# A change to a kernel

A Trainium2 kernel in raw Bass. Each change is traced through the code before it is run; then its result is given, and at the end why.

## The inputs

From the reference program:

~~~python
D_MODEL = 1024
BATCH = 1
SEQ = 256
DEPTH = 1
HEAD_DIM = 64
GDN_HEADS = 6
GDN_CONV = 4
GDN_CHUNK = 64
GDN_WIDTH = GDN_HEADS * HEAD_DIM
NSA_HEADS = 6
NSA_KV_HEADS = 2
NSA_GROUP = NSA_HEADS // NSA_KV_HEADS
NSA_WIDTH = NSA_HEADS * HEAD_DIM
NSA_KV_WIDTH = NSA_KV_HEADS * HEAD_DIM
CMP_LEN = 32
CMP_STRIDE = 16
CMP_HIDDEN = 256
SEL_BLOCK = 64
SEL_TOPK = 16
WINDOW = 512
Q_BLOCK = 128
FORCED_SCORE = 1e4
POOL_WINDOWS = (2, 4, 8, 16)
POOL_GROUP_DIM = 64
POOL_WIDTH = 4 * POOL_GROUP_DIM
D_MIX = GDN_WIDTH + NSA_WIDTH + POOL_WIDTH
IN_SPLITS = (3 * GDN_WIDTH, GDN_WIDTH, GDN_HEADS, GDN_HEADS, NSA_WIDTH, 6 * NSA_KV_WIDTH, 3 * NSA_HEADS, POOL_WIDTH)
D_IN = 3 * GDN_WIDTH + GDN_WIDTH + GDN_HEADS + GDN_HEADS + NSA_WIDTH + 6 * NSA_KV_WIDTH + 3 * NSA_HEADS + POOL_WIDTH
D_FF = 4 * D_MODEL
EPS = 1e-6
CHUNK = 64
FOX_HEADS = 8
FOX_HEAD_DIM = 64
FOX_WIDTH = FOX_HEADS * FOX_HEAD_DIM
DIFF_HEADS = 4
DIFF_HEAD_DIM = 64
DIFF_V_DIM = 2 * DIFF_HEAD_DIM
def setup_inputs(seed=0):
    out = dict(first_inputs(seed))
    for name, value in second_inputs(seed + 1).items():
        if name != "x":
            out[name + "_2"] = value
    return out
def setup_inputs(seed=0):
    import zlib
    import numpy as np
    out = dict(_drawn_inputs(seed))
    spreads = {}
    factors = {'norm_mix': 2.941,
     'gdn_norm': 5.953,
     'nsa_q_norm': 8.0,
     'nsa_k_norm': 8.0,
     'g_mix_2': 4.197,
     'lam_q1_2': 8.0,
     'lam_k1_2': 6.343,
     'lam_q2_2': 3.446,
     'lam_k2_2': 2.944,
     'g_subln_2': 4.478,
     'g_moe_2': 5.411,
     'b_group_2': 4.885,
     'b_expert_2': 6.787,
     'g_final_2': 5.639}
    for name, (base, spread) in spreads.items():
        noise = np.random.default_rng([zlib.crc32(name.encode()), seed]).standard_normal(out[name].shape)
        drawn = base * np.exp(spread * noise) if base else spread * noise
        out[name] = __import__('jax').numpy.asarray(drawn.astype(out[name].dtype))
    for name, factor in factors.items():
        out[name] = (out[name] * factor).astype(out[name].dtype)
    return out
~~~

## The kernel

This version passes the check below. Parts that the changes do not touch are left out, as marked.

~~~python
from contextlib import ExitStack
import numpy as np
# ... lines 3 to 8 stand in the diff
AX = mybir.AxisListType.X
P = 128
T = 256
NT = T // P
D = 1024
KD = D // P
# ... lines 15 to 17 left out
GH = 6
CHUNK = 64
NCH = T // CHUNK
GW = GH * HD
# ... lines 22 to 24 left out
NKV = 2
# ... lines 26 to 28 left out
CM = CMP_LEN * HD // P
POOLS = (2, 4, 8, 16)
FF = 4096
FT = FF // P
FOX = 8
DIF = 4
# ... lines 35 to 41 left out
CONSTS = {}
# ... lines 43 to 58 left out
        at, w = CONSTS[name]
# ... lines 60 to 95 left out
VEC = {}
# ... lines 97 to 99 left out
    VEC[_name] = (_at, _w)
    _at += _w
NVEC = _at
ROWS = {}
# ... lines 104 to 114 left out
GFIRST = {k: min(i for i, g in enumerate(GROUPS) if g[0] == k) for k in ("nsa", "fox", "dif")}
GLAST = {k: max(i for i, g in enumerate(GROUPS) if g[0] == k) + 1 for k in ("nsa", "fox", "dif")}
def attention_tasks(kind):
    first, last = GFIRST[kind], GLAST[kind]
# ... lines 119 to 125 left out
TASKS = [("vec",)]
# ... lines 127 to 148 left out
for _n in range(NCH):
    TASKS += [("wS", _n), ("qS", _n)]
    if _n < NCH - 1:
        TASKS.append(("kV", _n))
# ... lines 153 to 159 stand in the diff
TASKS += [("hT", 2, i) for i in range(4)]
# ... lines 161 to 166 left out
TASKS += [("foxY", i) for i in range(4)]
# ... lines 168 to 174 stand in the diff
BANKS = 8
WIN_COLS = [(0, 512), (512, 1024), (1024, 1536), (1536, 1932), (1932, 2444), (2444, 2700), (2700, 2974)]
WIN_LAST = [("qkv", 1), ("qkv", 3), ("z", 1), ("baq", 1), ("kv4", 1), ("kvw", 1), ("gu", 1)]
# ... lines 178 to 180 left out
UNITS = [(("win", i), WIN_LAST[i]) for i in range(7)]
# ... lines 182 to 185 left out
UNITS += [(("win2", i), W2_COLS[i][2]) for i in range(10)]
# ... lines 187 to 192 stand in the diff
        sems = {}
        def sb(name, shape, dt=F32):
            return ctx.enter_context(nc.sbuf_tensor(name, shape, dt))
        def sem(name):
            if name not in sems:
# ... lines 198 to 206 stand in the diff
        vT = sb("vT", [P, NVEC])
# ... lines 208 to 211 left out
        w_ff = sb("w_ff", [P, KD, FOX])
# ... lines 213 to 219 stand in the diff
            v = arena[:, at:at + n]
            if len(dims) == 2:
                v = v.rearrange("p (a b) -> p a b", b=dims[1])
            elif len(dims) == 3:
                v = v.rearrange("p (a b c) -> p a b c", b=dims[1], c=dims[2])
            elif len(dims) == 4:
                v = v.rearrange("p (a b c d) -> p a b c d", b=dims[1], c=dims[2], d=dims[3])
            return v
        used = [0]
        def tiny(*dims):
            n = int(np.prod(dims))
            at = used[0]
# ... lines 232 to 239 left out
        def const(name):
            at, w = CONSTS[name]
            return cst[:, at:at + w]
        def vec(name, i):
            return vT[:, VEC[name][0] + i:VEC[name][0] + i + 1]
        def row(name):
            at, w = ROWS[name]
# ... lines 247 to 253 left out
        alibi = bias_c[:, :].rearrange("p (h n) -> p h n", h=DIF)
# ... lines 255 to 260 stand in the diff
        nsa_qr = cut(6912, NT, NH * HD)
# ... lines 262 to 300 left out
        g_state = cut(14592, 3, P)
# ... lines 302 to 309 stand in the diff
        dqT = cut(11776, 2 * DIF, T)
        dkT = cut(13824, DIF, T)
        fv = cut(14848, NT, FOX * HD)
        dv = cut(15872, NT, 2 * DIF * HD)
# ... lines 314 to 318 left out
        oaT = cut(10752, 4, T)
# ... lines 320 to 325 stand in the diff
        act = cut(7168, 512)
# ... lines 327 to 348 left out
        ba, beta, g_log, g_t1, g_t2 = tiny(NT, 2 * GH), tiny(12), tiny(12), tiny(12), tiny(12)
# ... lines 350 to 362 left out
        def filled(eng, *task):
            eng.wait_ge(sem("psum_full"), TASK[task] + 1)
            return bank[TASK[task] % BANKS]
        def emptied(*task):
            return sem(f"bank_free{TASK[task] % BANKS}")
        def taken(eng, *task):
            eng.wait_ge(emptied(*task), TASK[task] // BANKS + 1)
        class Chain:
            def __init__(self, eng, name):
                self.eng, self.sem, self.n = eng, sem(name), 0
            def __call__(self, ins):
                self.n += 1
                ins.then_inc(self.sem, 1)
# ... lines 376 to 388 stand in the diff
                lo, hi = WIN_COLS[name[1]]
                return a["w_in"][0][:, lo:hi].rearrange("(k p) n -> p k n", p=P)
            if kind == "cmp1":
                return a["cmp_w1"][0, name[1]].rearrange("(k p) n -> p k n", p=P)
            if kind == "wout":
                return a["w_out"][0][:, name[1] * 512:(name[1] + 1) * 512].rearrange("(k p) n -> p k n", p=P)
            if kind == "w1":
                return a["w_ffn1"][0][:, name[1] * 512:(name[1] + 1) * 512].rearrange("(k p) n -> p k n", p=P)
            if kind == "w2":
                return a["w_ffn2"][0][name[1] * 512:(name[1] + 1) * 512, :].rearrange("(k p) n -> p k n", p=P)
            if kind == "win2":
                lo, hi = W2_COLS[name[1]][:2]
                return a["w_in_2"][0][:, lo:hi].rearrange("(k p) n -> p k n", p=P)
            if kind == "pa":
                return a["w_pa_2"][0].rearrange("(k p) n -> p k n", p=P)
            if kind == "pb":
                return a["w_pb_2"][0].rearrange("(k p) n -> p k n", p=P)
            return a["w_o_2"][0][:, name[1] * 512:(name[1] + 1) * 512].rearrange("(k p) n -> p k n", p=P)
# ... lines 407 to 413 stand in the diff
        block = ctx.enter_context(nc.Block())
        @block.sync
# ... lines 416 to 428 stand in the diff
                sp.dma_start(expert_view(k), src).then_inc(sem(f"landed{eslot[k]}"), 16)
# ... lines 430 to 437 stand in the diff
                    slot_free(k, it)
                    expert_unit(k, it)
            sp.wait_ge(sem("passes_known"), 1)
# ... lines 441 to 454 left out
        def _(pe):
# ... lines 456 to 463 left out
            def full(mm):
                mm.then_inc(sem("psum_full"), 1)
# ... lines 466 to 468 left out
            def turn_rows(stage):
                for i in range(4):
                    b = empty("hT", stage, i)
                    if i == 0:
                        pe.wait_ge(sem("xn_ready"), NT * (stage + 1))
# ... lines 474 to 478 left out
# ... lines 479 to 504 stand in the diff
            pe.wait_ge(sem("vrow_in"), 16 * len(VEC))
# ... lines 506 to 518 stand in the diff
# ... lines 519 to 743 left out
            for n in range(NCH):
                t, lo = n // 2, (n % 2) * CHUNK
# ... lines 746 to 774 left out
            for t in range(NT):
# ... lines 776 to 779 left out
# ... lines 780 to 803 stand in the diff
                                mm.then_inc(sem("w2_used"), 1)
            turn_rows(2)
# ... lines 806 to 828 stand in the diff
# ... lines 829 to 856 left out
# ... lines 857 to 871 stand in the diff
# ... lines 872 to 940 left out
        def _(dve):
            v = Chain(dve, "dve_own")
            TT, TS, STT, RED, CP = (nc.vector.tensor_tensor, nc.vector.tensor_scalar,
                                    nc.vector.scalar_tensor_tensor, nc.vector.tensor_reduce, nc.vector.tensor_copy)
            def normalize(stage):
                for t in range(NT):
# ... lines 947 to 950 left out
                    else:
                        v(ins)
                        v.own()
# ... lines 954 to 968 stand in the diff
                v.own()
                v(nc.vector.reciprocal(ap, ap))
            def add_to_x(*task):
# ... lines 972 to 974 left out
                TT(o, b[:, :], o, ALU.add).then_inc(emptied(*task), 1)
# ... lines 976 to 983 stand in the diff
                for s in range(1, CONV):
                    for j in range(n):
# ... lines 986 to 988 left out
                        if s == CONV - 1 and j == n - 1:
                            ins.then_inc(emptied("qkv", i), 1)
# ... lines 991 to 996 stand in the diff
            v.own()
            STT(g_t1, g_x, -1.0, g_x, ALU.mult, ALU.max).then_inc(sem("softplus_in"), 1)
# ... lines 999 to 1001 left out
            dve.wait_ge(sem("softplus_ln"), 1)
# ... lines 1003 to 1176 left out
            for lev in range(6):
                for bt in range(3):
                    u = slice(4 * bt, 4 * bt + 4)
                    b = filled(dve, "invP", lev, bt)[:, :].rearrange("p (u n) -> p u n", n=P)
                    TT(inv_p[:, u, :], b, over(invmask[:, lev, :], 4), ALU.mult).then_inc(emptied("invP", lev, bt), 1)
                for bt in range(3):
                    u = slice(4 * bt, 4 * bt + 4)
                    for name, m in ((("invQ", inv_d),) if lev < 5 else ()) + (("invR", inv_t),):
                        b = filled(dve, name, lev, bt)[:, :].rearrange("p (u n) -> p u n", n=P)
# ... lines 1186 to 1191 stand in the diff
                taken(dve, "u", t)
                TT(g_vn[r, t, :], g_u[r, t, :], b[r, 0:GW], ALU.subtract).then_inc(emptied("wS", n), 1)
# ... lines 1194 to 1217 left out
            v(TT(o12, o12, wide(go_rs, HD), ALU.mult))
# ... lines 1219 to 1232 stand in the diff
            for i in range(2):
# ... lines 1234 to 1237 left out
            v(STT(lam, lam_s[:, 1:2], -LAM0, lam_s[:, 0:1], ALU.add, ALU.subtract))
# ... lines 1239 to 1244 stand in the diff
            taken(dve, "ff")
            STT(f_t, f_x, -1.0, f_x, ALU.mult, ALU.max).then_inc(sem("softplus_in"), 1)
            dve.wait_ge(sem("softplus_ln"), 2)
            STT(f_log, f_x, 0.0, f_t, ALU.min, ALU.subtract).then_inc(sem("f_log_ready"), 1)
            def take_heads(name, dst, scale):
                dve.wait_ge(sem("zero_q"), 1)
                for i in range(2):
                    b = filled(dve, name, i)[:, :].rearrange("p (a b) -> p a b", b=T)
                    for hh in range(2):
                        r = slice(hh * HD, (hh + 1) * HD)
# ... lines 1255 to 1266 stand in the diff
                CP(dif_o[:, 4 * t:4 * t + 4, :].rearrange("p a b -> p (a b)"), filled(dve, "difO", t)[:, :])\
# ... lines 1268 to 1273 left out
            dve.wait_ge(sem("d_rs_ready"), 1)
# ... lines 1275 to 1298 stand in the diff
            TT(logit, b[:, 0:NT * W].rearrange("p (t n) -> p t n", t=NT), over(rows[:, at:at + W], NT), ALU.add)\
# ... lines 1300 to 1390 left out
        def _(act):
            c = Chain(act, "act_own")
            ACTV, CPY = nc.scalar.activation, ACT.Copy
            act.dma_start(cst[:, :], consts).then_inc(sem("const_in"), 16)
# ... lines 1395 to 1403 left out
                act.dma_start(vrow[at:at + w, :], src).then_inc(sem("vrow_in"), 16)
            for name, (at, w) in ROWS.items():
                src = {"a_log": a["a_log"][0], "dt_bias": a["dt_bias"][0], "gdn_norm": a["gdn_norm"][0],
# ... lines 1407 to 1418 left out
            at = 1536
# ... lines 1420 to 1425 left out
            def rms(stage, junk):
                for t in range(NT):
                    if 1 <= stage <= 3:
                        taken(act, ("mix", "ff2", "wo")[stage - 1], t, 1)
                    c(ACTV(junk[:, t, :], x_sb[:, t, :], ACT.Square, accum_out=ssx[:, stage, t:t + 1]))
# ... lines 1431 to 1453 stand in the diff
                    ins = ACTV(conv[:, f, :], b[:, j * T:(j + 1) * T], CPY, scale=vec("conv_w", (CONV - 1) * QF + f))
# ... lines 1455 to 1459 left out
            for t in range(NT):
                ACTV(z_silu[:, t, :], filled(act, "z", t)[:, 0:GW], ACT.Silu).then_inc(emptied("z", t), 1)
            for i in range(5):
                taken(act, "qkv", i)
                s = conv[:, 2 * i:2 * i + (2 if i < 4 else 1), :]
# ... lines 1465 to 1470 stand in the diff
                c(ACTV(beta[:, t * GH:(t + 1) * GH], b[:, 0:GH], ACT.Exp, scale=-1.0))
                if t == 1:
                    act.wait_ge(sem("rows_in"), 16 * len(ROWS))
                    ACTV(ealog, row("a_log"), ACT.Exp).then_inc(sem("small_exp"), 1)
                for j in range(NKV):
                    q = b[:, 2 * GH + j * NG * HD:2 * GH + (j + 1) * NG * HD].rearrange("p (g d) -> p g d", d=HD)
# ... lines 1477 to 1492 stand in the diff
                copy_out(nsa_v[:, t, 1, :], b[:, 2 * HD:4 * HD], "kvw", t)
            for t in range(NT):
                b = filled(act, "gu", t)
# ... lines 1496 to 1501 stand in the diff
# ... lines 1502 to 1523 left out
            def exps(g):
# ... lines 1525 to 1531 left out
                for i in range(n):
                    ins = ACTV(pr[:, i * W:(i + 1) * W], sc[:, i * W:(i + 1) * W], ACT.Exp,
                               bias=nmx[:, g % 2, i:i + 1], accum_out=esum[:, g % 2, i:i + 1])
# ... lines 1535 to 1556 left out
            last = b[:, 24:24 + NCH * GH].rearrange("p (n q two) -> p n q two", q=3, two=2)
# ... lines 1558 to 1568 left out
            def tile3(*task):
                return filled(act, *task)[:, 0:GW].rearrange("p (j n) -> p j n", n=P)
# ... lines 1571 to 1573 left out
            for t in range(NT):
                b = tile3("gT", "q", t)
                for hh in range(2):
                    r = slice(hh * HD, (hh + 1) * HD)
                    ins = ACTV(g_kbqT[r, hh::2, 1, t * P:(t + 1) * P], b[r, :, :], CPY)
# ... lines 1579 to 1584 stand in the diff
# ... lines 1585 to 1587 left out
# ... lines 1588 to 1637 stand in the diff
            ACTV(e21, e21, ACT.Exp).then_inc(sem("route_exp"), 1)
# ... lines 1639 to 1657 left out
        def _(pool):
            GT = nc.gpsimd.tensor_tensor
# ... lines 1660 to 1665 left out
            pool.wait_ge(sem("const_in"), 16)
# ... lines 1667 to 1671 left out
            GT(decay, decay, over(const("le_chunk"), 12), ALU.mult).then_inc(sem("decay_ready"), 1)
# ... lines 1673 to 1675 left out
# ... lines 1676 to 1682 stand in the diff
# ... lines 1683 to 1713 left out
~~~

## The check

Each version is built for the chip and then run in the instruction-level simulator with its race detector on. The run must end, and the outputs must be finite and agree with the reference within bounds. A version can fail by a data race, a semaphore race, a deadlock, NaN or inf, wrong values, a read of memory that it has not written, or a refusal by the build. The simulator fills memory that was never written with NaN and refuses most reads of bytes that still belong to an earlier tile.

## Change 1, to the kernel above

~~~diff
--- before.py
+++ after.py
@@ -3,6 +3,7 @@
 import concourse.bass as bass
 from concourse import mybir
 F32 = mybir.dt.float32
+F32R = mybir.dt.float32r
 I32 = mybir.dt.int32
 ALU = mybir.AluOpType
 ACT = mybir.ActivationFunctionType
@@ -153,7 +154,7 @@
     if _n % 2 == 1:
         TASKS.append(("o", _n // 2))
 TASKS += [("gdnY", t) for t in range(NT)]
-TASKS += [("mix", t, h) for t in range(NT) for h in range(2)]
+TASKS += [("mix", t, h) for h in range(2) for t in range(NT)]
 TASKS += [("hT", 1, i) for i in range(4)]
 TASKS += [("ff1", i) for i in range(FT // 2)]
 TASKS += [("ff2", t, h) for t in range(NT) for h in range(2)]
@@ -168,7 +169,7 @@
 TASKS += attention_tasks("dif")
 TASKS += [("difO", t) for t in range(NT)] + [("difT", t) for t in range(NT)]
 TASKS += [("pa", i) for i in range(4)] + [("pb", i) for i in range(4)]
-TASKS += [("wo", t, h) for t in range(NT) for h in range(2)]
+TASKS += [("wo", t, h) for h in range(2) for t in range(NT)]
 TASKS += [("hT", 3, i) for i in range(4)]
 TASKS += [("route",), ("rank",), ("count",)]
 TASK = {name: i for i, name in enumerate(TASKS)}
@@ -187,6 +188,10 @@
 UNITS += [(("pa",), ("pa", 3)), (("pb",), ("pb", 3))]
 UNITS += [(("wo2", h), ("wo", 1, h)) for h in range(2)]
 UNIT = {name: i for i, (name, _) in enumerate(UNITS)}
+SPLITS = [name for name, _ in UNITS if name[0] != "cmp1"]
+SPLIT = {name: i for i, name in enumerate(SPLITS)}
+PARTS = 4
+RAW = 2
 SLOTS = 6
 def mixer_block_kernel(nc, a, consts, band_c, alibi_c, out):
     with ExitStack() as ctx:
@@ -198,9 +203,16 @@
                 sems[name] = ctx.enter_context(nc.semaphore(name))
             return sems[name]
         bank = [ctx.enter_context(nc.psum_tensor(f"bank{i}", [P, 512], F32)) for i in range(BANKS)]
-        ring = sb("ring", [P, SLOTS, 4096])
+        twins = {}
+        def two_types(name, shape):
+            with nc.sbuf_tensor(name + "_r", shape, F32R) as twin:
+                twins[name] = twin
+            return sb(name, shape)
+        def rounded(ap):
+            return bass.AP(tensor=twins[ap.tensor.name], offset=ap.offset, ap=ap.ap)
+        ring = two_types("ring", [P, SLOTS, 4096])
         x_sb = sb("x_sb", [P, NT, D])
-        yT = sb("yT", [P, KD, T])
+        yT = two_types("yT", [P, KD, T])
         cst = sb("cst", [P, NCONST])
         bias_c = sb("bias_c", [P, NBAND])
         vrow = sb("vrow", [NVEC, P])
@@ -213,7 +225,7 @@
         w_route = sb("w_route", [P, KD, NGRP + EXPERTS])
         passes = sb("passes", [1, 1], I32)
         AR = 19968
-        arena = sb("arena", [P, AR])
+        arena = two_types("arena", [P, AR])
         def cut(at, *dims):
             n = int(np.prod(dims))
             assert at + n <= AR
@@ -255,6 +267,8 @@
         invmask = const("invmask").rearrange("p (l n) -> p l n", l=6)
         xn = cut(0, NT, D)
         hT = cut(2048, KD, T)
+        hT_lo = [cut(15360, KD, T), yT[:, :, :], yT[:, :, :]]
+        y_lo = cut(16896, KD, T)
         conv = cut(4608, QF, T)
         z_silu = cut(19200, NT, GW)
         nsa_q = cut(6912, NT, NG * NKV, HD)
@@ -302,8 +316,11 @@
         g_upd = cut(14976, 3, P)
         g_osq = cut(15360, NT, GW)
         g_y = cut(16128, NT, GW)
-        ff_hT = cut(4608, FT, T)
-        ff_r = cut(12800, 2, 512)
+        ff_r = cut(0, 2, 512)
+        ff_main, ff_rest = cut(4096, FT - 2, T), cut(1024, 2, T)
+        ff_lo = cut(11776, FT, T)
+        def ff_hi(k, n=1):
+            return ff_main[:, k:k + n, :] if k < FT - 2 else ff_rest[:, k - FT + 2:k - FT + 2 + n, :]
         gates = cut(4608, 16, T)
         fqT = cut(8704, FOX, T)
         fkT = cut(10752, FOX // 2, T)
@@ -320,6 +337,8 @@
         obT = cut(13824, 4, T)
         dif_o = cut(16896, NT * DIF, 2 * HD)
         dif_sq = cut(17920, NT * DIF, 2 * HD)
+        oaT_lo, obT_lo = cut(8704, 4, T), cut(17920, 4, T)
+        y2_hi, y2_lo = cut(8704, KD, T), cut(11776, KD, T)
         mix_b = cut(14848, 2, 512)
         xg = cut(4608, 2, KD, P)
         act1 = cut(6656, 512)
@@ -376,13 +395,11 @@
             def own(self):
                 if self.n:
                     self.eng.wait_ge(self.sem, self.n)
-        def unit(name):
-            return ring[:, UNIT[name] % SLOTS, :]
         def landed(eng, name):
-            eng.wait_ge(sem(f"landed{UNIT[name] % SLOTS}"), 16 * (UNIT[name] // SLOTS + 1))
+            eng.wait_ge(sem(f"landed{UNIT[name] % RAW}"), 16 * (UNIT[name] // RAW + 1))
         NA = len(UNITS)
-        eslot = [(NA + k) % SLOTS for k in range(6)]
-        ebase = [len([u for u in range(NA) if u % SLOTS == s]) for s in eslot]
+        eslot = list(range(SLOTS))
+        ebase = [len([u for u in range(NA) if u % RAW == s]) if s < RAW else 0 for s in eslot]
         def unit_source(name):
             kind = name[0]
             if kind == "win":
@@ -407,7 +424,28 @@
         def unit_view(name):
             src = unit_source(name)
             k, n = src.shape[1], src.shape[2]
-            return unit(name)[:, 0:k * n].rearrange("p (k n) -> p k n", k=k)
+            return ring[:, UNIT[name] % RAW, 0:k * n].rearrange("p (k n) -> p k n", k=k)
+        def high_low(name):
+            src = unit_source(name)
+            k, n = src.shape[1], src.shape[2]
+            at = RAW + 2 * (SPLIT[name] % 2)
+            return [rounded(ring[:, at + i, 0:k * n].rearrange("p (k n) -> p k n", k=k)) for i in range(2)]
+        def split_step(name, q):
+            src = unit_source(name)
+            n = src.shape[1] * src.shape[2] // PARTS
+            at = RAW + 2 * (SPLIT[name] % 2)
+            cols = slice(q * n, (q + 1) * n)
+            return ring[:, UNIT[name] % RAW, cols], ring[:, at, cols], ring[:, at + 1, cols]
+        def split_free(eng, name):
+            s = SPLIT[name]
+            if s >= 2:
+                before, last = UNITS[UNIT[SPLITS[s - 2]]]
+                if last is None:
+                    eng.wait_ge(sem("w2_used"), before[1] + 1)
+                else:
+                    eng.wait_ge(sem("psum_full"), TASK[last] + 1)
+        def split_ready(eng, name):
+            eng.wait_ge(sem("lo_ready"), PARTS * (SPLIT[name] + 1))
         def expert_view(k):
             v = ring[:, eslot[k], :]
             return v.rearrange("p (k n) -> p k n", n=512 if k < 4 else D)
@@ -416,13 +454,16 @@
         def _(sp):
             sp.dma_start(x_sb[:, :, :], a["x"][0].rearrange("(t p) n -> p t n", p=P)).then_inc(sem("x_in"), 16)
             for u, (name, _) in enumerate(UNITS):
-                if u >= SLOTS:
-                    before, last = UNITS[u - SLOTS]
-                    if last is None:
-                        sp.wait_ge(sem("w2_used"), before[1] + 1)
+                if u == 0:
+                    sp.wait_ge(sem("const_in"), 16)
+                    sp.wait_ge(sem("vrow_in"), 16 * len(VEC))
+                if u >= RAW:
+                    before, last = UNITS[u - RAW]
+                    if before in SPLIT:
+                        split_ready(sp, before)
                     else:
                         sp.wait_ge(sem("psum_full"), TASK[last] + 1)
-                sp.dma_start(unit_view(name), unit_source(name)).then_inc(sem(f"landed{u % SLOTS}"), 16)
+                sp.dma_start(unit_view(name), unit_source(name)).then_inc(sem(f"landed{u % RAW}"), 16)
             def expert_unit(k, pair, shown=None):
                 w = a[("w1_2", "w3_2", "w2_2")[k // 2]][0]
                 src = w[pair * 2 + k % 2].rearrange("(k p) n -> p k n", p=P)
@@ -430,8 +471,11 @@
             def slot_free(k, it):
                 sp.wait_ge(sem(("h1_full", "h3_full", "y_full")[k // 2]), it * (1 if k < 4 else 2))
             for k in range(6):
-                before, last = UNITS[NA - SLOTS + k]
-                sp.wait_ge(sem("psum_full"), TASK[last] + 1)
+                if k < RAW:
+                    split_ready(sp, [name for name, _ in UNITS[-RAW:] if UNIT[name] % RAW == k][0])
+                else:
+                    last = [name for name in SPLITS[-2:] if SPLIT[name] % 2 == (k - RAW) // 2][0]
+                    sp.wait_ge(sem("psum_full"), TASK[UNITS[UNIT[last]][1]] + 1)
                 expert_unit(k, 0)
             with sp.Fori(1, PAIRS) as it:
                 for k in range(6):
@@ -479,26 +523,28 @@
             def hT_ready(stage):
                 for i in range(4):
                     taken(pe, "hT", stage, i)
-            def features(task, unit_name, cols, group, src=None, k_tiles=KD):
+            def features(task, unit_name, cols, group, src, k_tiles=KD):
                 b = empty(*task)
-                landed(pe, unit_name)
-                w = unit_view(unit_name)
-                src = hT if src is None else src
+                split_ready(pe, unit_name)
+                wh, wl = high_low(unit_name)
+                xh, xl = (rounded(s) for s in src)
                 for j in range(group):
-                    c = cols + j * P
+                    c = slice(cols + j * P, cols + (j + 1) * P)
                     for k in range(k_tiles):
-                        mm = pe.matmul(b[:, j * T:(j + 1) * T], w[:, k, c:c + P], src[:, k, :],
-                                       start=(k == 0), stop=(k == k_tiles - 1))
-                full(mm)
-            def tokens(task, unit_name, t, cols=0, width=None, src=None):
+                        for i, (w, x) in enumerate(((wl, xh), (wh, xh), (wh, xl))):
+                            mm = pe.matmul(b[:, j * T:(j + 1) * T], w[:, k, c], x[:, k, :],
+                                           start=(k == 0 and i == 0), stop=(k == k_tiles - 1 and i == 2))
+                full(mm)
+            def tokens(task, unit_name, t, src, cols=0, width=None):
                 b = empty(*task)
-                landed(pe, unit_name)
-                w = unit_view(unit_name)
-                width = w.shape[2] - cols if width is None else width
-                src = hT if src is None else src
+                split_ready(pe, unit_name)
+                wh, wl = high_low(unit_name)
+                width = wh.shape[2] - cols if width is None else width
+                xh, xl = (rounded(s) for s in src)
                 for k in range(KD):
-                    mm = pe.matmul(b[:, 0:width], src[:, k, t * P:(t + 1) * P], w[:, k, cols:cols + width],
-                                   start=(k == 0), stop=(k == KD - 1))
+                    for i, (w, x) in enumerate(((wh, xl), (wh, xh), (wl, xh))):
+                        mm = pe.matmul(b[:, 0:width], x[:, k, t * P:(t + 1) * P], w[:, k, cols:cols + width],
+                                       start=(k == 0 and i == 0), stop=(k == KD - 1 and i == 2))
                 full(mm)
             b = empty("vec")
             pe.wait_ge(sem("const_in"), 16)
@@ -506,13 +552,14 @@
             full(turn(b[:, 0:NVEC], vrow[:, :]))
             turn_rows(0)
             hT_ready(0)
+            h0 = (hT, hT_lo[0])
             for i in range(5):
-                features(("qkv", i), ("win", i // 2), (i % 2) * 2 * P, 2 if i < 4 else 1)
-            for t in range(NT):
-                tokens(("z", t), ("win", 2), t, P, GW)
+                features(("qkv", i), ("win", i // 2), (i % 2) * 2 * P, 2 if i < 4 else 1, h0)
+            for t in range(NT):
+                tokens(("z", t), ("win", 2), t, h0, P, GW)
             for s, u in (("baq", 3), ("kv4", 4), ("kvw", 5), ("gu", 6)):
                 for t in range(NT):
-                    tokens((s, t), ("win", u), t)
+                    tokens((s, t), ("win", u), t, h0)
             for t in range(NT):
                 taken(pe, "gu", t)
             pe.wait_ge(sem("band_in"), 16)
@@ -780,24 +827,27 @@
                 full(mm)
             for task in (("poolY", 0), ("poolY", 1), ("nsaY", 2), ("gdnY", 0), ("gdnY", 1)):
                 taken(pe, *task)
-            for t in range(NT):
-                for h in range(2):
-                    tokens(("mix", t, h), ("wout", h), t, src=yT)
+            pe.wait_ge(sem("y_split"), 2)
+            for h in range(2):
+                for t in range(NT):
+                    tokens(("mix", t, h), ("wout", h), t, (yT[:, :, :], y_lo))
             turn_rows(1)
             hT_ready(1)
             for i in range(FT // 2):
-                features(("ff1", i), ("w1", i // 2), (i % 2) * 2 * P, 2)
+                features(("ff1", i), ("w1", i // 2), (i % 2) * 2 * P, 2, (hT, hT_lo[1]))
             acc = [empty("ff2", t, h) for t in range(NT) for h in range(2)]
             for i in range(8):
-                landed(pe, ("w2", i))
+                split_ready(pe, ("w2", i))
                 pe.wait_ge(sem("ff_h_ready"), 2 * i + 2)
-                w = unit_view(("w2", i))
+                wh, wl = high_low(("w2", i))
                 for k in range(4):
+                    xh, xl = rounded(ff_hi(4 * i + k)[:, 0, :]), rounded(ff_lo[:, 4 * i + k, :])
                     for t in range(NT):
                         for h in range(2):
-                            mm = pe.matmul(acc[2 * t + h][:, :], ff_hT[:, 4 * i + k, t * P:(t + 1) * P],
-                                           w[:, k, h * 512:(h + 1) * 512],
-                                           start=(i == 0 and k == 0), stop=(i == 7 and k == 3))
+                            for j, (w, x) in enumerate(((wh, xl), (wh, xh), (wl, xh))):
+                                mm = pe.matmul(acc[2 * t + h][:, :], x[:, t * P:(t + 1) * P],
+                                               w[:, k, h * 512:(h + 1) * 512],
+                                               start=(i == 0 and k == 0 and j == 0), stop=(i == 7 and k == 3 and j == 2))
                             if i == 7 and k == 3:
                                 full(mm)
                             elif k == 3 and t == 1 and h == 1:
@@ -806,23 +856,25 @@
             hT_ready(2)
             b = empty("ff")
             pe.wait_ge(sem("w_ff_in"), 16)
+            h2 = (hT, hT_lo[2])
             for t in range(NT):
                 for k in range(KD):
-                    mm = pe.matmul(b[:, t * FOX:(t + 1) * FOX], hT[:, k, t * P:(t + 1) * P], w_ff[:, k, :],
-                                   start=(k == 0), stop=(k == KD - 1))
+                    for x in h2:
+                        mm = pe.matmul(b[:, t * FOX:(t + 1) * FOX], x[:, k, t * P:(t + 1) * P], w_ff[:, k, :],
+                                       start=(k == 0 and x is hT), stop=(k == KD - 1 and x is not hT))
             full(mm)
             for s, u in (("fq", 0), ("fk", 1)):
                 for i in range(2):
-                    features((s, i), ("win2", u), i * 2 * P, 2)
-            for t in range(NT):
-                tokens(("fv", t), ("win2", 2), t)
+                    features((s, i), ("win2", u), i * 2 * P, 2, h2)
+            for t in range(NT):
+                tokens(("fv", t), ("win2", 2), t, h2)
             for s, u in (("dq", 3), ("dk", 4)):
                 for i in range(2):
-                    features((s, i), ("win2", u), i * 2 * P, 2)
-            for t in range(NT):
-                tokens(("dv", t), ("win2", 5), t)
+                    features((s, i), ("win2", u), i * 2 * P, 2, h2)
+            for t in range(NT):
+                tokens(("dv", t), ("win2", 5), t, h2)
             for i in range(8):
-                features(("gate", i), ("win2", 6 + i // 2), (i % 2) * 2 * P, 2)
+                features(("gate", i), ("win2", 6 + i // 2), (i % 2) * 2 * P, 2, h2)
             for task in [(s, i) for s in ("fq", "fk", "fv", "dq", "dk", "dv") for i in range(2)]:
                 taken(pe, *task)
             pe.wait_ge(sem("f_cols_ready"), NT)
@@ -857,15 +909,15 @@
             for i in range(4):
                 taken(pe, "foxY", i)
             for i in range(4):
-                features(("pa", i), ("pa",), i * 2 * P, 2, oaT, 4)
+                features(("pa", i), ("pa",), i * 2 * P, 2, (oaT, oaT_lo), 4)
             for t in range(NT):
                 taken(pe, "difT", t)
             for i in range(4):
-                features(("pb", i), ("pb",), i * 2 * P, 2, obT, 4)
-            pe.wait_ge(sem("yT2_ready"), 4)
-            for t in range(NT):
-                for h in range(2):
-                    tokens(("wo", t, h), ("wo2", h), t, src=yT)
+                features(("pb", i), ("pb",), i * 2 * P, 2, (obT, obT_lo), 4)
+            pe.wait_ge(sem("y2_lo_ready"), 4)
+            for h in range(2):
+                for t in range(NT):
+                    tokens(("wo", t, h), ("wo2", h), t, (y2_hi, y2_lo))
             turn_rows(3)
             hT_ready(3)
             b = empty("route")
@@ -954,15 +1006,26 @@
                         dve.wait_ge(sem("g_moe_in"), 16)
                         TT(xn[:, t, :], xn[:, t, :], bias_c[:, 0:D], ALU.mult).then_inc(sem("xn_ready"), 1)
             def take_hT(stage, name):
+                for i in range(4):
+                    b = filled(dve, "hT", stage, i)
+                    dve.wait_ge(sem("hT_hi_ready"), 4 * stage + i + 1)
+                    for j in range(2):
+                        k = 2 * i + j
+                        ins = STT(rounded(hT_lo[stage][:, k, :]), b[:, j * T:(j + 1) * T], vec(name, k),
+                                  hT[:, k, :], ALU.mult, ALU.subtract)
+                        v(ins) if j == 0 else ins.then_inc(emptied("hT", stage, i), 1)
+            def take_rows():
                 for i in (0, 2):
-                    b = filled(dve, "hT", stage, i)
-                    if name is None:
-                        CP(hT[:, 2 * i:2 * i + 2, :], b[:, :].rearrange("p (a b) -> p a b", b=T))\
-                            .then_inc(emptied("hT", stage, i), 1)
-                        continue
-                    v(TS(hT[:, 2 * i, :], b[:, 0:T], vec(name, 2 * i), None, ALU.mult))
-                    TS(hT[:, 2 * i + 1, :], b[:, T:2 * T], vec(name, 2 * i + 1), None, ALU.mult)\
-                        .then_inc(emptied("hT", stage, i), 1)
+                    b = filled(dve, "hT", 3, i)
+                    CP(hT[:, 2 * i:2 * i + 2, :], b[:, :].rearrange("p (a b) -> p a b", b=T))\
+                        .then_inc(emptied("hT", 3, i), 1)
+            def split(*name, steps=range(PARTS)):
+                for q in steps:
+                    w, hi, lo = split_step(name, q)
+                    dve.wait_ge(sem("hi_ready"), PARTS * SPLIT[name] + q + 1)
+                    TT(rounded(lo), w, hi, ALU.subtract).then_inc(sem("lo_ready"), 1)
+            def low(dst, b, hi, *task):
+                TT(rounded(dst), b, hi, ALU.subtract).then_inc(emptied(*task), 1)
             def sigmoid_end(ap, count):
                 dve.wait_ge(sem("small_exp"), count)
                 v(TS(ap, ap, 1.0, None, ALU.add))
@@ -976,8 +1039,12 @@
             CP(vT[:, :], filled(dve, "vec")[:, 0:NVEC]).then_inc(emptied("vec"), 1)
             taken(dve, "vec")
             normalize(0)
+            split("win", 0)
             take_hT(0, "norm_mix")
+            split("win", 1)
             for i in range(5):
+                if i in (2, 4):
+                    split("win", i // 2 + 1)
                 b = filled(dve, "qkv", i)
                 dve.wait_ge(sem("tap_ready"), i + 1)
                 n = 2 if i < 4 else 1
@@ -991,6 +1058,8 @@
                         else:
                             v(ins)
                     v.own()
+            for i in (4, 5, 6):
+                split("win", i)
             taken(dve, "baq", 1)
             dve.wait_ge(sem("rows_in"), 16 * len(ROWS))
             v(TT(g_x.rearrange("p (t h) -> p t h", t=NT), ba[:, :, GH:], over(row("dt_bias"), NT), ALU.add))
@@ -1186,6 +1255,8 @@
                         if lev == 0:
                             dve.wait_ge(sem("inv_start"), 2)
                         TT(m[:, u, :], m[:, u, :], b, ALU.subtract).then_inc(emptied(name, lev, bt), 1)
+                if lev < 4:
+                    split("wout", lev // 2, steps=range(2 * (lev % 2), 2 * (lev % 2) + 2))
             for n in range(NCH):
                 t, r = n // 2, slice((n % 2) * CHUNK, (n % 2 + 1) * CHUNK)
                 b = filled(dve, "wS", n)
@@ -1219,14 +1290,29 @@
             v.own()
             TT(y12, y12, o12, ALU.mult).then_inc(sem("gdn_y_ready"), 1)
             for t in range(NT):
-                for h in range(2):
+                dve.wait_ge(sem("gdn_hi_ready"), t + 1)
+                b = filled(dve, "gdnY", t)[:, 0:GW].rearrange("p (j n) -> p j n", n=P)
+                low(y_lo[:, 0:3, t * P:(t + 1) * P], b, yT[:, 0:3, t * P:(t + 1) * P], "gdnY", t)
+            for h in range(2):
+                for t in range(NT):
                     add_to_x("mix", t, h)
+                if h == 0:
+                    split("w1", 0)
             normalize(1)
             take_hT(1, "norm_ffn")
+            split("w1", 1)
             for i in range(FT // 2):
-                taken(dve, "ff1", i)
+                if i % 2 == 0 and i > 0:
+                    split(*(("w1", i // 2 + 1) if i < 14 else ("w2", 0)))
+                dve.wait_ge(sem("ff_hi_ready"), i + 1)
                 r = ff_r[:, i % 2, :].rearrange("p (a b) -> p a b", b=T)
-                TT(ff_hT[:, 2 * i:2 * i + 2, :], r, r, ALU.mult).then_inc(sem("ff_h_ready"), 1)
+                v(TT(r, r, r, ALU.mult))
+                v.own()
+                TT(rounded(ff_lo[:, 2 * i:2 * i + 2, :]), r, ff_hi(2 * i, 2), ALU.subtract)\
+                    .then_inc(sem("ff_h_ready"), 1)
+            for i in range(1, 8):
+                split("w2", i)
+            split("win2", 0)
             for t in range(NT):
                 for h in range(2):
                     add_to_x("ff2", t, h)
@@ -1239,6 +1325,7 @@
             v(TS(row("g_subln"), row("g_subln"), 1.0 - LAM0, None, ALU.mult))
             normalize(2)
             take_hT(2, "g_mix")
+            split("win2", 1)
             b = filled(dve, "ff")
             TT(f_x, b[:, 0:NT * FOX].rearrange("p (t h) -> p t h", t=NT), over(row("b_fgate"), NT), ALU.add)\
                 .then_inc(emptied("ff"), 1)
@@ -1255,12 +1342,24 @@
                         ins = TS(dst[r, 4 * i + hh:4 * i + hh + 3:2, :], b[r, :, :], scale, None, ALU.mult)
                         v(ins) if hh == 0 else ins.then_inc(emptied(name, i), 1)
             take_heads("fq", fqT, HD ** -0.5)
+            split("win2", 2)
+            split("win2", 3)
             for t in range(NT):
                 CP(fv[:, t, :], filled(dve, "fv", t)[:, :]).then_inc(emptied("fv", t), 1)
+            split("win2", 4)
             take_heads("dq", dqT, HD ** -0.5)
+            split("win2", 5)
+            split("win2", 6)
             for t in range(NT):
                 CP(dv[:, t, :], filled(dve, "dv", t)[:, :]).then_inc(emptied("dv", t), 1)
+            for i in (7, 8, 9):
+                split("win2", i)
+            split("pa")
+            split("pb")
             attention("fox")
+            for i in range(4):
+                dve.wait_ge(sem("oa_hi_ready"), i + 1)
+                low(oaT_lo[:, i, :], filled(dve, "foxY", i)[:, 0:T], oaT[:, i, :], "foxY", i)
             dve.wait_ge(sem("alibi_in"), 16)
             attention("dif")
             for t in range(NT):
@@ -1275,24 +1374,38 @@
             v(TT(dif_o, dif_o, wide(d_rs, 2 * HD), ALU.mult))
             v.own()
             TT(dif_o, dif_o, over(row("g_subln"), NT * DIF), ALU.mult).then_inc(sem("dif_o_ready"), 1)
+            for t in range(NT):
+                dve.wait_ge(sem("ob_hi_ready"), t + 1)
+                low(obT_lo[:, :, t * P:(t + 1) * P], filled(dve, "difT", t)[:, :].rearrange("p (j n) -> p j n", n=P),
+                    obT[:, :, t * P:(t + 1) * P], "difT", t)
             for i in range(8):
                 taken(dve, "gate", i)
             for i in range(4):
                 b = filled(dve, "pa", i)[:, :].rearrange("p (a b) -> p a b", b=T)
                 TT(yT[:, 2 * i:2 * i + 2, :], gates[:, 2 * i:2 * i + 2, :], b, ALU.mult).then_inc(emptied("pa", i), 1)
+            split("wo2", 0)
+            def y2_low(i):
+                dve.wait_ge(sem("y2_hi_ready"), i + 1)
+                TT(rounded(y2_lo[:, 2 * i:2 * i + 2, :]), yT[:, 2 * i:2 * i + 2, :], y2_hi[:, 2 * i:2 * i + 2, :],
+                   ALU.subtract).then_inc(sem("y2_lo_ready"), 1)
             for i in range(4):
                 b = filled(dve, "pb", i)[:, :].rearrange("p (a b) -> p a b", b=T)
+                if i >= 2:
+                    dve.wait_ge(sem("yT2_ready"), i - 1)
                 m = mix_b[:, i % 2, :].rearrange("p (a b) -> p a b", b=T)
                 TT(m, gates[:, 8 + 2 * i:10 + 2 * i, :], b, ALU.mult).then_inc(emptied("pb", i), 1)
                 taken(dve, "pb", i)
                 y = yT[:, 2 * i:2 * i + 2, :]
                 TT(y, y, m, ALU.add).then_inc(sem("yT2_ready"), 1)
-                dve.wait_ge(sem("yT2_ready"), i + 1)
-            for t in range(NT):
-                for h in range(2):
+                if i > 0:
+                    y2_low(i - 1)
+            y2_low(3)
+            split("wo2", 1)
+            for h in range(2):
+                for t in range(NT):
                     add_to_x("wo", t, h)
             normalize(3)
-            take_hT(3, None)
+            take_rows()
             b = filled(dve, "route")
             W = NGRP + EXPERTS
             at = ROWS["b_group"][0]
@@ -1431,23 +1544,34 @@
                     c.own()
                     rms_reciprocal(c, ssx[:, stage, t:t + 1], rsx[:, stage, t:t + 1], D, "rms_ready")
             def take_hT(stage, name):
+                for i in range(4):
+                    b = filled(act, "hT", stage, i)
+                    for j in range(2):
+                        k = 2 * i + j
+                        ins = ACTV(rounded(hT[:, k, :]), b[:, j * T:(j + 1) * T], CPY, scale=vec(name, k))
+                        c(ins) if j == 0 else ins.then_inc(sem("hT_hi_ready"), 1)
+            def take_rows():
                 for i in (1, 3):
-                    b = filled(act, "hT", stage, i)
-                    if name is None:
-                        ACTV(hT[:, 2 * i:2 * i + 2, :], b[:, :].rearrange("p (a b) -> p a b", b=T), CPY)\
-                            .then_inc(emptied("hT", stage, i), 1)
-                        continue
-                    c(ACTV(hT[:, 2 * i, :], b[:, 0:T], CPY, scale=vec(name, 2 * i)))
-                    ACTV(hT[:, 2 * i + 1, :], b[:, T:2 * T], CPY, scale=vec(name, 2 * i + 1))\
-                        .then_inc(emptied("hT", stage, i), 1)
+                    copy_out(hT[:, 2 * i:2 * i + 2, :], filled(act, "hT", 3, i)[:, :].rearrange("p (a b) -> p a b", b=T),
+                             "hT", 3, i)
+            def split(*name, steps=range(PARTS)):
+                landed(act, name)
+                split_free(act, name)
+                for q in steps:
+                    w, hi, lo = split_step(name, q)
+                    ACTV(rounded(hi), w, CPY).then_inc(sem("hi_ready"), 1)
             def copy_out(dst, src, *task):
                 ACTV(dst, src, CPY).then_inc(emptied(*task), 1)
             act.preload_act_table_set("natural_log_exp_and_others")
             act.wait_ge(sem("x_in"), 16)
             rms(0, xn)
+            split("win", 0)
             taken(act, "vec")
             take_hT(0, "norm_mix")
+            split("win", 1)
             for i in range(5):
+                if i in (2, 4):
+                    split("win", i // 2 + 1)
                 b = filled(act, "qkv", i)
                 for j in range(2 if i < 4 else 1):
                     f = 2 * i + j
@@ -1465,6 +1589,7 @@
                 ins = ACTV(s, s, ACT.Silu)
                 c(ins) if i < 4 else ins.then_inc(sem("conv_ready"), 1)
             act.preload_act_table_set("natural_log_exp_and_others")
+            split("win", 4)
             for t in range(NT):
                 b = filled(act, "baq", t)
                 c(ACTV(ba[:, t, :], b[:, 0:2 * GH], CPY))
@@ -1477,16 +1602,14 @@
                     o = nsa_qr[:, t, :].rearrange("p (g j d) -> p j g d", j=NKV, d=HD)[:, j, :, :]
                     ins = ACTV(o, q, CPY)
                     c(ins) if j == 0 else ins.then_inc(emptied("baq", t), 1)
-            act.wait_ge(sem("softplus_in"), 1)
-            c(ACTV(g_t1, g_t1, ACT.Exp, scale=-1.0))
-            c.own()
-            ACTV(g_t2, g_t1, ACT.Ln, bias=1.0).then_inc(sem("softplus_ln"), 1)
+            split("win", 5)
             for t in range(NT):
                 b = filled(act, "kv4", t)
                 for i in range(2):
                     c(ACTV(cmp_in[:, t, :, i * HD:(i + 1) * HD], b[:, 0:4 * HD].rearrange("p (a d) -> p a d", d=HD), CPY))
                 c(ACTV(nsa_kr[:, t, 0, :], b[:, 4 * HD:6 * HD], CPY))
                 copy_out(nsa_v[:, t, 0, :], b[:, 6 * HD:8 * HD], "kv4", t)
+            split("win", 6)
             for t in range(NT):
                 b = filled(act, "kvw", t)
                 c(ACTV(nsa_kr[:, t, 1, :], b[:, 0:2 * HD], CPY))
@@ -1496,6 +1619,10 @@
                 ins = ACTV(nsa_gate[:, t, :], b[:, 0:3 * NH], ACT.Exp, scale=-1.0)
                 c(ins) if t == 0 else ins.then_inc(sem("small_exp"), 1)
                 copy_out(pool_in[:, t, :], b[:, 3 * NH:3 * NH + T], "gu", t)
+            act.wait_ge(sem("softplus_in"), 1)
+            c(ACTV(g_t1, g_t1, ACT.Exp, scale=-1.0))
+            c.own()
+            ACTV(g_t2, g_t1, ACT.Ln, bias=1.0).then_inc(sem("softplus_ln"), 1)
             act.wait_ge(sem("n_ss_ready"), 1)
             rms_reciprocal(c, n_ss[:, 0:20], n_rs[:, 0:20], HD, "n_rs_ready")
             act.wait_ge(sem("zero_nsa"), 1)
@@ -1579,6 +1706,8 @@
                     c(ins) if hh == 0 else ins.then_inc(emptied("gT", "q", t), 1)
             for t in range(NT):
                 copy_out(g_qdT[:, :, t * P:(t + 1) * P], tile3("gT", "qd", t), "gT", "qd", t)
+            for h in range(2):
+                split("wout", h)
             for t in range(NT):
                 copy_out(g_u[:, t, :], filled(act, "u", t)[:, 0:GW], "u", t)
                 copy_out(g_wT[:, :, t * P:(t + 1) * P], tile3("wT", t), "wT", t)
@@ -1588,50 +1717,76 @@
             act.wait_ge(sem("go_ss_ready"), 1)
             rms_reciprocal(c, go_ss, go_rs, HD, "go_rs_ready")
             for t in range(NT):
-                copy_out(yT[:, 0:3, t * P:(t + 1) * P], tile3("gdnY", t), "gdnY", t)
+                ACTV(rounded(yT[:, 0:3, t * P:(t + 1) * P]), tile3("gdnY", t), CPY)\
+                    .then_inc(sem("gdn_hi_ready"), 1)
+            split("w1", 0)
             rms(1, xn)
             take_hT(1, "norm_ffn")
+            split("w1", 1)
             for i in range(FT // 2):
+                if i % 2 == 0 and i > 0:
+                    split(*(("w1", i // 2 + 1) if i < 14 else ("w2", 0)))
                 b = filled(act, "ff1", i)
                 if i >= 2:
                     act.wait_ge(sem("ff_h_ready"), i - 1)
-                ACTV(ff_r[:, i % 2, :], b[:, :], ACT.Relu).then_inc(emptied("ff1", i), 1)
+                r = ff_r[:, i % 2, :]
+                ACTV(r, b[:, :], ACT.Relu).then_inc(emptied("ff1", i), 1)
+                taken(act, "ff1", i)
+                ACTV(rounded(ff_hi(2 * i, 2)), r.rearrange("p (a b) -> p a b", b=T), ACT.Square)\
+                    .then_inc(sem("ff_hi_ready"), 1)
+            for i in range(1, 8):
+                split("w2", i)
+            split("win2", 0)
             filled(act, "poolT", 1)
             act.dma_start(bias_c[:, :], alibi_c).then_inc(sem("alibi_in"), 16)
             act.wait_ge(sem("lam_in"), 1)
             ACTV(lam_s, lam_s, ACT.Exp).then_inc(sem("lam_exp"), 1)
             rms(2, xn)
             take_hT(2, "g_mix")
+            split("win2", 1)
             act.wait_ge(sem("softplus_in"), 2)
             c(ACTV(f_t, f_t, ACT.Exp, scale=-1.0))
             c.own()
             ACTV(f_t, f_t, ACT.Ln, bias=1.0).then_inc(sem("softplus_ln"), 1)
-            for s, dst in (("fk", fkT), ("dk", dkT)):
+            for s, dst, ahead in (("fk", fkT, (2,)), ("dk", dkT, (3, 4, 5))):
+                for i in ahead:
+                    split("win2", i)
                 for i in range(2):
                     copy_out(dst[:, 2 * i:2 * i + 2, :], filled(act, s, i)[:, :].rearrange("p (a b) -> p a b", b=T), s, i)
             act.preload_act_table(ACT.Sigmoid)
             for i in range(8):
+                if i % 2 == 0:
+                    if i == 0:
+                        split("win2", 6)
+                    split(*(("win2", 7 + i // 2) if i < 6 else ("pa",)))
                 b = filled(act, "gate", i)
                 c(ACTV(gates[:, 2 * i, :], b[:, 0:T], ACT.Sigmoid, bias=vec("b_gate", 2 * i)))
                 ACTV(gates[:, 2 * i + 1, :], b[:, T:2 * T], ACT.Sigmoid, bias=vec("b_gate", 2 * i + 1))\
                     .then_inc(emptied("gate", i), 1)
             act.preload_act_table_set("natural_log_exp_and_others")
+            split("pb")
             attention("fox")
             for i in range(4):
-                copy_out(oaT[:, i, :], filled(act, "foxY", i)[:, 0:T], "foxY", i)
+                ACTV(rounded(oaT[:, i, :]), filled(act, "foxY", i)[:, 0:T], CPY).then_inc(sem("oa_hi_ready"), 1)
             attention("dif")
             taken(act, "scores", len(GROUPS) - 1)
             act.dma_start(bias_c[:, 0:D], a["g_moe_2"][0].partition_broadcast(P)).then_inc(sem("g_moe_in"), 16)
             act.wait_ge(sem("d_ss_ready"), 1)
             rms_reciprocal(c, d_ss, d_rs, 2 * HD, "d_rs_ready")
             for t in range(NT):
-                copy_out(obT[:, :, t * P:(t + 1) * P], filled(act, "difT", t)[:, :].rearrange("p (j n) -> p j n", n=P),
-                         "difT", t)
+                ACTV(rounded(obT[:, :, t * P:(t + 1) * P]),
+                     filled(act, "difT", t)[:, :].rearrange("p (j n) -> p j n", n=P), CPY).then_inc(sem("ob_hi_ready"), 1)
+            split("wo2", 0)
+            for i in range(4):
+                act.wait_ge(sem("yT2_ready"), i + 1)
+                ACTV(rounded(y2_hi[:, 2 * i:2 * i + 2, :]), yT[:, 2 * i:2 * i + 2, :], CPY)\
+                    .then_inc(sem("y2_hi_ready"), 1)
+            split("wo2", 1)
             rms(3, xn)
             filled(act, "wo", 1, 1)
             fg = yT[:, 0:D // T, :].rearrange("p a b -> p (a b)")
             act.dma_start(fg, a["g_final_2"].partition_broadcast(P)).then_inc(sem("final_g_in"), 16)
-            take_hT(3, None)
+            take_rows()
             act.wait_ge(sem("group_in"), 1)
             ACTV(gtmp, gtmp, ACT.Exp).then_inc(sem("route_exp"), 1)
             act.wait_ge(sem("second_in"), 1)
@@ -1676,7 +1831,16 @@
             taken(pool, "gc")
             GT(g_qd, g_q, wide(e_gc, HD), ALU.mult)
             GT(g_kd, g_k, wide(e_rest, HD), ALU.mult).then_inc(sem("g_pool_ready"), 1)
-            filled(pool, "kk", GH - 1)
+            for i in range(GH):
+                taken(pool, "kk", i)
+            for task in (("nsaY", 0), ("nsaY", 1), ("nsaY", 2), ("poolY", 0), ("poolY", 1)):
+                taken(pool, *task)
+            y, lo = yT[:, 3:KD, :], y_lo[:, 3:KD, :]
+            nc.gpsimd.tensor_copy(rounded(lo), y).then_inc(sem("y_high"), 1)
+            pool.wait_ge(sem("y_high"), 1)
+            GT(rounded(lo), y, lo, ALU.subtract).then_inc(sem("y_split"), 1)
+            pool.wait_ge(sem("y_split"), 1)
+            nc.gpsimd.tensor_copy(rounded(y), y).then_inc(sem("y_split"), 1)
             nc.gpsimd.memset(g_state, 0.0).then_inc(sem("state_ready"), 1)
             filled(pool, "ff2", 1, 1)
             nc.gpsimd.memset(fqT, 0.0)
~~~

### Trace

1. Hunks in order.
- `F32R` added; the `mix` and `wo` tasks go h-major.
- `SPLITS`, `PARTS = 4`, `RAW = 2`; `ring`, `yT`, `arena` get float32r twins through `two_types` and `rounded`.
- New buffers: `hT_lo` (15360, then `yT` twice), `y_lo` 16896, `ff_r` 0, `ff_main` 4096, `ff_rest` 1024, `ff_lo` 11776, `oaT_lo`, `obT_lo`, `y2_hi`, `y2_lo`.
- Ring slots 0-1 hold raw weights, slots 2-5 two high/low pairs; `landed`, `eslot`, `ebase`, `split_free`, `split_ready`.
- SP waits on `lo_ready`; PE issues three matmuls per k.
- DVE and ACT gain `split`, `low`, new `take_hT`, and hand-offs `hT_hi_ready`, `gdn_hi_ready`, `ff_hi_ready`, `oa_hi_ready`, `ob_hi_ready`, `y2_*_ready`; the first softplus block on ACT moves later.
- Pool splits `yT[:, 3:KD]` with `y_high`, `y_split`.

2. Twins. The twin is freed at the end of its `with`, and `sb` follows with the same shape and 4-byte elements. Whether both get one address, and whether a write under one name counts for the other, is builder behaviour not printed; the verdict does not rest on it.

3. Split counters. ACT order: win 0-6, wout 0-1, w1 0-7, w2 0-7, win2 1-9 after win2 0, pa, pb, wo2 0-1. DVE keeps that order; its wout steps come as lev 0: 0-1, lev 1: 2-3 of wout 0, lev 2-3 for wout 1. Four increments per unit, so `PARTS * (SPLIT[name] + 1)` names the right unit. Lines 182-185 are left out, so the order in `UNITS` of wout, w1, w2 is not printed.

4. Raw slot reuse. SP loads unit u after `split_ready(sp, before)`; DVE's last subtract waited on `hi_ready`, so both readers of the raw slot are done. For `cmp1` the wait is `psum_full`. Closed by that wait.

5. Deadlock in the opening? ACT `split("win", 2)` at i=2 needs `psum_full` past qkv 1, which needs only win 0. `split("win", 3)` at i=4 needs qkv 3. `split("win", 4)` needs z 1: TASK qkv 0-4 would be 5-9 and z 10-11 if `vec` and four `hT` come first, banks freed early. `split("win", 5)` needs baq 1, after ACT's own baq loop. DVE's splits 4-6 precede `softplus_in`, and ACT's wait on it now stands after `split("win", 6)`. No cycle.

6. FFN loop. ACT at i=2 splits w1 2, needing ff1 1; at i=14 splits w2 0, needing w1 6's last task ff1 13, whose weights DVE finished at i=10. w2 1 needs ff1 15; w2 i needs `w2_used` ≥ i-1, PE needs `ff_h_ready` 2i+2 ≤ 16, all given by then. `split("win2", 0)` needs `w2_used` ≥ 7; PE increments for i=0..6, seven times. `split("win2", 1)` meets `before` = w2 7: with `last is None` the wait would be 8 and never met, but the passing SP code used the same formula, so unit w2 7 must carry a task in the omitted lines. Resolved by that constant.

7. `ff_r`. ACT: Relu into r, `taken(act, "ff1", i)`, Square into `ff_hi`, `ff_hi_ready`. DVE waits, squares r in place, `v.own()`, subtracts. ACT rewrites r at i+2 after `ff_h_ready` ≥ i+1. Ordered. `ff_r` and `ff_rest` lie in `xn` (0-2048), whose readers `turn_rows(1)` precede ff1 on PE. `ff_main` 4096+7680 = 11776, `ff_lo` ends 19968 = AR. `ff_lo` covers `y_lo`, last read by `mix`, long before.

8. PSUM banks in `take_hT`. ACT reads bank i, increments `hT_hi_ready` on j=1, a later instruction of an in-order queue after `c(ins)` on j=0; DVE waits `4 * stage + i + 1`, then reads the same bank. Counts: stage 0 gives 1-4, stage 2 gives 9-12. The same hand-off covers gdnY, foxY, difT. No two engines overlap on a bank.

9. Second-layer order. ACT: split win2 2 (needs fq 1), fk copies, splits 3, 4, 5 (need fk 1, fv 1, dq 1), dk copies. DVE: `take_heads("fq")`, splits 2, 3, fv copies, split 4, dq, splits 5, 6, dv copies. ACT split 6 needs dk 1; split 7 needs dv 1, needing split 5 low: given. DVE's dv copies follow split 6, which ACT gives before 7. Gate 0 needs a bank eight tasks back (fv 0 or near), freed. `split("pa")` needs gate 5, `split("pb")` gate 7. No cycle.

10. The pb loop on DVE. `y = yT[...]` is written by the pa loop's `TT` with `emptied("pa", i)`, and read by `TT(y, y, m, ALU.add)`. DVE never waits on `emptied("pa", i)`; this was so before, and `taken(dve, "pb", i)` waits on a later DVE instruction. For `mix_b`: i=2 rewrites m slot 0 after `yT2_ready` ≥ 1, i=3 after ≥ 2. `y2_low(i-1)` waits `y2_hi_ready`, which ACT gives after `yT2_ready`. Closed.

11. Aliases of y2. `y2_hi` 8704-10752 covers `oaT_lo` 8704-9728, read by pa; ACT's write follows `yT2_ready` 1, after pb 0 is full, after all pa. `y2_lo` 11776-13824 lies on `dqT`, dead after attention. `oaT_lo` overwrites `fqT` after foxY is full. `obT_lo` covers `dif_sq`, earlier DVE work. The `fg` DMA into `yT` follows `filled(act, "wo", 1, 1)`, which needs `y2_lo_ready` 4.

12. `hT_lo[1]` is `yT`, read by `mix`; DVE writes it after `filled(dve, "hT", 1, i)`, later on PE than the last mix. The pa loop rewrites `yT` after gate matmuls ended. `hT_lo[0]` at 15360-17408 is read until gu 1.

13. Pool. `y_lo[:, 3:8]` is 16896+768 = 17664 to 18944. Pool writes it after all `kk`, `nsaY`, `poolY` are taken, while the GDN phase still runs. `g_y` ends at 16896, `z_silu` starts at 19200; other GDN buffers are in lines 262-300, left out. Each pool step waits on the previous one's semaphore; `y_split` reaches 1, pool waits, then 2, which PE waits for. In-place rounding of y follows the subtract. `state_ready` now comes later; nsaY and poolY positions in `TASKS` are left out.

14. wout. ACT splits wout 0 and 1, needing kvw 1 and gu 1. DVE's part lies inside the inverse loop; ACT's splits come after the gT copies and before `u`, so they precede any wait on the inverse. ACT `split("w1", 0)` needs the last task of wout 0; DVE splits w1 0 after h=0 adds. With h-major tasks `("mix", 1, 0)` comes before the h=1 tasks; the `wo` tuple `("wo", 1, h)` fits. `rms` waits `taken(act, ..., t, 1)`; the h=0 add is earlier on DVE, as in the former order.

15. Expert loads. k=0,1 wait for the last raw users' low parts; k=2-5 wait for the wo task last reading that pair. `ebase` counts loads on `landed0/1`, zero on the rest. Consistent.

16. Values. The three products drop only low×low. The `ff` matmul sums hT and its low part in fp32, with `start` on the first only.

17. Weighing. No certain fault appears in the printed lines. The riskiest printed access is ACT's write of `y2_hi` over `oaT_lo`, closed by `act.wait_ge(sem("yT2_ready"), i + 1)`. Remaining doubt lies in the twin tensors, float32r writes, and pool's early `y_lo` write beside unprinted buffers. A pass is forecast, narrowly.

Verdict before the run: it passes the check (chance of passing: 55 in 100).

### Result

The version read memory that it had not written, or went out of bounds.

~~~text
RuntimeError: Attempt to read data for sbuf tensor ring (id: 7) accessed memory that's potentially conflicting with
  - ring_r (line 208, 
~~~

## Trying a fix

The message refuses a read through `ring` of bytes held by `ring_r`; 208 is the line allocating the twin, and the id 7 belongs to `ring`. ACT writes the high half with `ACTV(rounded(hi), w, CPY)`, thus as `ring_r`, then `TT(rounded(lo), w, hi, ALU.subtract)` on DVE reads it as `ring`. The raw `w` is both loaded and read as `ring`. So each reader must use the name of the last writer. The same slip stands in `take_hT`, `low`, the FFN subtract, `y2_low` and Pool's subtract. The `ff` matmul also reads `hT` and `hT_lo[2]` under plain names, beside float32 `w_ff`. A mixed-type matmul is avoided by summing both parts into a float32 copy over `xn`, dead once all stage-2 transposes are full.

~~~diff
--- before.py
+++ after.py
@@ -270,4 +270,5 @@
         hT_lo = [cut(15360, KD, T), yT[:, :, :], yT[:, :, :]]
         y_lo = cut(16896, KD, T)
+        h_sum = cut(0, KD, T)
         conv = cut(4608, QF, T)
         z_silu = cut(19200, NT, GW)
@@ -858,9 +859,9 @@
             pe.wait_ge(sem("w_ff_in"), 16)
             h2 = (hT, hT_lo[2])
+            pe.wait_ge(sem("h_sum_ready"), 1)
             for t in range(NT):
                 for k in range(KD):
-                    for x in h2:
-                        mm = pe.matmul(b[:, t * FOX:(t + 1) * FOX], x[:, k, t * P:(t + 1) * P], w_ff[:, k, :],
-                                       start=(k == 0 and x is hT), stop=(k == KD - 1 and x is not hT))
+                    mm = pe.matmul(b[:, t * FOX:(t + 1) * FOX], h_sum[:, k, t * P:(t + 1) * P], w_ff[:, k, :],
+                                   start=(k == 0), stop=(k == KD - 1))
             full(mm)
             for s, u in (("fq", 0), ("fk", 1)):
@@ -1013,5 +1014,5 @@
                         k = 2 * i + j
                         ins = STT(rounded(hT_lo[stage][:, k, :]), b[:, j * T:(j + 1) * T], vec(name, k),
-                                  hT[:, k, :], ALU.mult, ALU.subtract)
+                                  rounded(hT[:, k, :]), ALU.mult, ALU.subtract)
                         v(ins) if j == 0 else ins.then_inc(emptied("hT", stage, i), 1)
             def take_rows():
@@ -1024,7 +1025,7 @@
                     w, hi, lo = split_step(name, q)
                     dve.wait_ge(sem("hi_ready"), PARTS * SPLIT[name] + q + 1)
-                    TT(rounded(lo), w, hi, ALU.subtract).then_inc(sem("lo_ready"), 1)
+                    TT(rounded(lo), w, rounded(hi), ALU.subtract).then_inc(sem("lo_ready"), 1)
             def low(dst, b, hi, *task):
-                TT(rounded(dst), b, hi, ALU.subtract).then_inc(emptied(*task), 1)
+                TT(rounded(dst), b, rounded(hi), ALU.subtract).then_inc(emptied(*task), 1)
             def sigmoid_end(ap, count):
                 dve.wait_ge(sem("small_exp"), count)
@@ -1309,5 +1310,5 @@
                 v(TT(r, r, r, ALU.mult))
                 v.own()
-                TT(rounded(ff_lo[:, 2 * i:2 * i + 2, :]), r, ff_hi(2 * i, 2), ALU.subtract)\
+                TT(rounded(ff_lo[:, 2 * i:2 * i + 2, :]), r, rounded(ff_hi(2 * i, 2)), ALU.subtract)\
                     .then_inc(sem("ff_h_ready"), 1)
             for i in range(1, 8):
@@ -1326,4 +1327,8 @@
             normalize(2)
             take_hT(2, "g_mix")
+            for i in range(4):
+                taken(dve, "hT", 2, i)
+            v.own()
+            TT(h_sum, rounded(hT), rounded(hT_lo[2]), ALU.add).then_inc(sem("h_sum_ready"), 1)
             split("win2", 1)
             b = filled(dve, "ff")
@@ -1387,5 +1392,5 @@
             def y2_low(i):
                 dve.wait_ge(sem("y2_hi_ready"), i + 1)
-                TT(rounded(y2_lo[:, 2 * i:2 * i + 2, :]), yT[:, 2 * i:2 * i + 2, :], y2_hi[:, 2 * i:2 * i + 2, :],
+                TT(rounded(y2_lo[:, 2 * i:2 * i + 2, :]), yT[:, 2 * i:2 * i + 2, :], rounded(y2_hi[:, 2 * i:2 * i + 2, :]),
                    ALU.subtract).then_inc(sem("y2_lo_ready"), 1)
             for i in range(4):
@@ -1839,5 +1844,5 @@
             nc.gpsimd.tensor_copy(rounded(lo), y).then_inc(sem("y_high"), 1)
             pool.wait_ge(sem("y_high"), 1)
-            GT(rounded(lo), y, lo, ALU.subtract).then_inc(sem("y_split"), 1)
+            GT(rounded(lo), y, rounded(lo), ALU.subtract).then_inc(sem("y_split"), 1)
             pool.wait_ge(sem("y_split"), 1)
             nc.gpsimd.tensor_copy(rounded(y), y).then_inc(sem("y_split"), 1)
~~~

Every printed read of rounded bytes now uses the name that wrote them. The float32 sum fills 0 to 2048 after the last transpose of `xn`, and PE waits for it before `ff`; later work there follows `ff` in PE order. New risks are a float32r input beside a float32 one on DVE and Pool, and one more semaphore. The first stop came very early, so races over `y_lo`, a circular wait or wrong values may still be hidden behind it. Chance of passing: 57 in 100.

The patched version passed the check.

The run confirms the naming cause; the patched version was not run on a chip. With twin and original at one address, as `two_types` intends, the changed reads take the same bytes, so they only quiet the check. The `ff` hunk, not tested alone, does more than rename: DVE adds the two parts into a float32 copy, PE issues one matmul per k in place of two, and PE waits for the copy. The claim that "later work there follows `ff` in PE order" rests on left-out lines.

## Why change 1 failed

The deciding rule comes from the check: most reads of bytes that belong to another tile are refused. The message and the passing patch show that the simulator decides this by tensor name, not by address alone. The waits on `hi_ready` and `hT_hi_ready` had only put the reads after the writes. Before the change each of these regions had one name. If both names share one address, as `two_types` intends, likely only the checker objects; on a chip this is not run.

The trace in hindsight. Step 2 reached the place and left it: "whether a write under one name counts for the other, is builder behaviour not printed; the verdict does not rest on it." The pass forecast rested on exactly that. The printed rules pointed to a failure in both cases. With separate addresses, no instruction has written plain `ring[:, 2, ...]` before DVE reads its first `hi`. With one address, the bytes were last written as `ring_r`, and the rule on bytes of another tile warned against reading them as `ring`.

Steps 3 and 4 counted `hi_ready` and `lo_ready` correctly, but did not compare the name that ACT writes with the name that DVE reads. Step 8 closed the `take_hT` hand-off on ordering alone. Steps 7, 10, 13 and 16 passed over the same pairing in the FFN, `y2_low`, Pool's subtract and the `ff` matmul. Step 17's "No certain fault appears in the printed lines" is false for that reason; it filed the twins under "Remaining doubt" and named the wrong riskiest access. The patched version kept the change's split counters and slot waits and passed, so the run shows no second fault there.

To carry over. When a change gives one SBUF region a second tensor name, for another dtype or any other reason, list for each read the name under which those bytes were last written. A semaphore orders the two accesses but does not make a read under the other name acceptable to the simulator.
